# A change to a kernel

A Trainium2 kernel in Tile. Each change is traced through the code before it is run; then its result is given, and at the end why.

## The inputs

From the reference program:

~~~python
D_MODEL = 1024
BATCH = 1
SEQ = 256
DEPTH = 1
HEAD_DIM = 64
N_HEADS_MOBA = 8
N_HEADS_SB = 8
MOBA_WIDTH = N_HEADS_MOBA * HEAD_DIM
SB_WIDTH = N_HEADS_SB * HEAD_DIM
N_BRANCHES = 2
IN_WIDTH = 3 * MOBA_WIDTH + 3 * SB_WIDTH + N_BRANCHES * D_MODEL
MOBA_BLOCK = 256
MOBA_TOPK = 3
MOBA_Q_CHUNK = 16
SB_Q_BLOCK = 128
D_FF = 2816
CONV_WIDTH = 3
REL_BUCKETS = 32
REL_MAX_DIST = 128
NORM_EPS = 1e-6
NEG_INF = -1e30
kernel_name = 'hybrid_moba_stickbreaking_convffn_block'
_drawn_inputs = setup_inputs
def setup_inputs(seed: int = 0) -> dict:
    key = jax.random.key(seed)
    ks = jax.random.split(key, 16)
    f32 = jnp.float32
    nrm = lambda k, shp, sc: jax.random.normal(k, shp, f32) * sc
    return {
        'x': nrm(ks[0], (BATCH, SEQ, D_MODEL), 1.0),
        'c': nrm(ks[1], (BATCH, D_MODEL), 1.0),
        'w_ada': nrm(ks[2], (DEPTH, D_MODEL, 6 * D_MODEL), D_MODEL ** -0.5),
        'b_ada': nrm(ks[3], (DEPTH, 6 * D_MODEL), 0.02),
        'g_mix': 1.0 + nrm(ks[4], (DEPTH, D_MODEL), 0.05),
        'w_in': nrm(ks[5], (DEPTH, D_MODEL, IN_WIDTH), D_MODEL ** -0.5),
        'w_br_moba': nrm(ks[6], (DEPTH, MOBA_WIDTH, D_MODEL), MOBA_WIDTH ** -0.5),
        'w_br_sb': nrm(ks[7], (DEPTH, SB_WIDTH, D_MODEL), SB_WIDTH ** -0.5),
        'w_out': nrm(ks[8], (DEPTH, D_MODEL, D_MODEL), D_MODEL ** -0.5),
        'rel_bias': nrm(ks[9], (N_HEADS_MOBA, REL_BUCKETS), 0.5),
        'g_ffn': 1.0 + nrm(ks[10], (DEPTH, D_MODEL), 0.05),
        'w_up': nrm(ks[11], (DEPTH, D_MODEL, 2 * D_FF), D_MODEL ** -0.5),
        'w_conv': nrm(ks[12], (DEPTH, CONV_WIDTH, 2 * D_FF), CONV_WIDTH ** -0.5),
        'b_conv': nrm(ks[13], (DEPTH, 2 * D_FF), 0.02),
        'w_down': nrm(ks[14], (DEPTH, D_FF, D_MODEL), D_FF ** -0.5),
        'g_final': 1.0 + nrm(ks[15], (D_MODEL,), 0.05),
    }
def setup_inputs(seed=0):
    import zlib
    import numpy as np
    out = dict(_drawn_inputs(seed))
    spreads = {}
    factors = {'b_conv': 4.883}
    for name, (base, spread) in spreads.items():
        noise = np.random.default_rng([zlib.crc32(name.encode()), seed]).standard_normal(out[name].shape)
        drawn = base * np.exp(spread * noise) if base else spread * noise
        out[name] = __import__('jax').numpy.asarray(drawn.astype(out[name].dtype))
    for name, factor in factors.items():
        out[name] = (out[name] * factor).astype(out[name].dtype)
    return out
~~~

## The kernel

This version passes the check below. Parts that the changes do not touch are left out, as marked.

~~~python
import math
from contextlib import ExitStack
import concourse.bass as bass
import concourse.tile as tile
from concourse import mybir
from concourse.masks import make_identity
from concourse._compat import with_exitstack
F32 = mybir.dt.float32
F32R = mybir.dt.float32r
AF = mybir.ActivationFunctionType
ALU = mybir.AluOpType
AX = mybir.AxisListType
PSUM = bass.MemoryType.PSUM
DRAM = bass.MemoryType.DRAM
P = 128
D = 1024
KT = D // P
S = 256
NT = S // P
HD = 64
NH = 8
HW = NH * HD
NHP = NH // 2
DFF = 2816
NF = DFF // P
BUCKETS = 32
MAXD = 128
EPS = 1e-6
NEG = -1e30
def bucket_ranges():
    half = BUCKETS // 2
    def bucket(n):
        if n < half:
            return n
        v = half + int(math.log(n / half) / math.log(MAXD / half) * (BUCKETS - half) + 1e-9)
        return min(v, BUCKETS - 1)
    out = {}
    for n in range(S):
        b = bucket(n)
        lo, hi = out.get(b, (n, n))
        out[b] = (min(lo, n), max(hi, n))
    return out
@with_exitstack
def block_kernel(ctx: ExitStack, tc: tile.TileContext, x, c, w_ada, b_ada, g_mix, w_in, w_br_moba,
# ... lines 45 to 50 left out
    start = ExitStack()
    start.enter_context(tc.manual_schedule())
    const = ctx.enter_context(tc.tile_pool(name="const", bufs=1))
    rawp = ctx.enter_context(tc.tile_pool(name="rawp", bufs=3))
    whp = ctx.enter_context(tc.tile_pool(name="whp", bufs=6))
    wlp = ctx.enter_context(tc.tile_pool(name="wlp", bufs=6))
    adap = ctx.enter_context(tc.tile_pool(name="adap", bufs=2))
    small = ctx.enter_context(tc.tile_pool(name="small", bufs=2))
    mm = ctx.enter_context(tc.tile_pool(name="mm", bufs=3, space=PSUM))
    pp = ctx.enter_context(tc.tile_pool(name="pp", bufs=1, space=PSUM))
    sm = ctx.enter_context(tc.tile_pool(name="sm", bufs=4, space=PSUM))
    dram = ctx.enter_context(tc.tile_pool(name="dram", bufs=1, space=DRAM))
    att_scope, st_scope = ExitStack(), ExitStack()
    attb = att_scope.enter_context(tc.tile_pool(name="attb", bufs=1))
    toep = attb.tile([P, NH, S], F32, tag="gb", name="toep")
    st = st_scope.enter_context(tc.tile_pool(name="st", bufs=1))
    def bank(pool, name):
        return pool.tile([P, 512], F32, tag="bank", name=name)
    def slot(tag, shape, dtype, name):
        return const.tile(shape, dtype, tag=tag, name=name)
    cr = const.tile([KT, P], F32, name="cr")
    nc.sync.dma_start(cr, c.rearrange("o (r p) -> (o r) p", p=P))
    xs = []
    for t in range(NT):
        xt = slot(f"x{t}", [P, D], F32, f"x{t}")
        nc.scalar.dma_start(xt, x[t * P:(t + 1) * P, :])
        xs.append(xt)
    nc.scalar.preload_act_table_set("natural_log_exp_and_others")
    ones = const.tile([P, P], F32, name="ones")
    nc.vector.memset(ones, 1.0)
    neghalf = const.tile([P, 1], F32, name="neghalf")
    nc.vector.memset(neghalf, -0.5)
    ident = const.tile([P, P], F32, name="ident")
    nc.gpsimd.affine_select(ident, ones, pattern=[[1, P]], base=0, channel_multiplier=-1,
                            compare_op=ALU.is_equal, fill=0.0)
    ca = const.tile([P, KT], F32, name="ca")
    ce = const.tile([P, KT], F32, name="ce")
    cps = bank(sm, "cps")
    nc.tensor.transpose(cps[:, :KT], cr, ident[:KT, :KT])
    nc.scalar.activation(ce, cps[:, :KT], AF.Exp, scale=-1.0)
    nc.vector.tensor_scalar(ce, ce, 1.0, None, op0=ALU.add)
    nc.vector.reciprocal(ce, ce)
    nc.vector.tensor_mul(ca, ce, cps[:, :KT])
    cw = const.tile([P, KT, 32], F32, name="cw")
# ... lines 95 to 97 left out
    def warm_up(n):
        for _ in range(n):
            nc.tensor.matmul(warm[:, 0:P], ones, ident, start=True, stop=True)
    warm_up(12)
    def rstd_of(ss, name):
        ms = small.tile([P, 1], F32, tag="ms", name=f"ms_{name}")
        if ss.shape[1] == 2:
            nc.vector.tensor_add(ms, ss[:, 0:1], ss[:, 1:2])
            nc.vector.tensor_scalar(ms, ms, 1.0 / D, EPS, op0=ALU.mult, op1=ALU.add)
        else:
            nc.vector.tensor_scalar(ms, ss, 1.0 / D, EPS, op0=ALU.mult, op1=ALU.add)
        r = small.tile([P, 1], F32, tag="rstd", name=f"rstd_{name}")
        nc.gpsimd.tensor_tensor(r, ms, neghalf, op=ALU.pow)
        return r
    def raw_tile(name):
        return rawp.tile([P, 2048], F32, tag="raw", name=f"raw_{name}")
    def split_hi(t, a, name):
        wh = whp.tile([P, 1024], F32R, tag="wh", name=f"wh_{name}")
        nc.scalar.copy(wh, t[:, a:a + 1024])
        return wh
    def split_lo(t, a, name, wh, eng):
        wl = wlp.tile([P, 1024], F32R, tag="wl", name=f"wl_{name}")
        eng.tensor_sub(wl, t[:, a:a + 1024], wh.bitcast(F32))
        return wl
    def hilo(hi, lo, src_, scale=None):
        if scale is None:
            nc.scalar.copy(hi, src_)
            nc.vector.tensor_sub(lo, src_, hi.bitcast(F32))
        else:
            nc.scalar.activation(hi, src_, AF.Copy, scale=scale)
            nc.vector.scalar_tensor_tensor(lo, src_, scale, hi.bitcast(F32), op0=ALU.mult,
                                           op1=ALU.subtract)
    def hilo2(hi, lo, src_, scale=None):
        if scale is None:
            nc.scalar.copy(hi, src_)
        else:
            nc.scalar.activation(hi, src_, AF.Copy, scale=scale)
        yield 1
        if scale is None:
            nc.vector.tensor_sub(lo, src_, hi.bitcast(F32))
        else:
            nc.vector.scalar_tensor_tensor(lo, src_, scale, hi.bitcast(F32), op0=ALU.mult, op1=ALU.subtract)
    def tiles(*ts):
        def at(k):
            for t in ts:
                if k < t.shape[1]:
                    return t[:, k, :]
                k -= t.shape[1]
        return at
    def mm3(ps, xh, xl, k, t, wh, wl, c0, first, last):
        sl = slice(t * P, (t + 1) * P)
        n = ps.shape[-1]
        for i, (sx, w) in enumerate(((xh, wh), (xh, wl), (xl, wh))):
            nc.tensor.matmul(ps, sx(k)[:, sl], w[:, c0:c0 + n], start=first and i == 0, stop=last and i == 2)
    PAIRS, RAWS = 6, 3
    class Stage:
        def __init__(self, nm, kts, loader, xh, xl, finish, fm=False, half=False):
            self.half, self.cols = half, 256 if half else 512
            self.nm, self.kts, self.loader = nm, kts, loader
            self.xh, self.xl, self.finish = xh, xl, finish
            self.fm = fm
            self.ps = [None] * NT
    class Stream:
        def __init__(self):
            self.units, self.raws = [], []
            self.banks, self.four = 0, False
            self.loaded = self.split_ = self.high = 0
            self.look = lambda u: (u + 2, u + 2)
            self.left, self.w = {}, {}
            self.events = 0
            self.on_pool = ()
        def add(self, st):
            first = len(self.units)
            per, each = 2048 // st.cols, 1024 // st.cols
            for k0 in range(0, st.kts, per):
                n = min(per, st.kts - k0)
                self.raws.append((st, k0, n, len(self.units)))
                for kk in range(0, n, each):
                    self.left[len(self.units)] = NT
                    self.units.append((st, k0 + kk, len(self.raws) - 1, kk))
            return range(first, len(self.units))
        def add_two(self, sts):
            first = len(self.units)
            self.raws.append((sts[0], 0, 8, first))
            for i, st in enumerate(sts):
                self.left[len(self.units)] = NT
                self.units.append((st, 0, len(self.raws) - 1, 4 * i))
            return range(first, first + 2)
        def ahead(self, u):
            while self.loaded < len(self.raws) and self.loaded < RAWS + self.raw_done():
                st, k0, n, _ = self.raws[self.loaded]
                t = raw_tile(f"{st.nm}_{k0}")
                st.loader(t[:, :n * st.cols].rearrange("p (k f) -> p k f", f=st.cols), k0, n)
                self.w[("raw", self.loaded)] = t
                self.loaded += 1
            oldest = min((v for v, l in self.left.items() if l), default=len(self.units))
            last = min(len(self.units), oldest + PAIRS)
            high, low = self.look(u)
            if self.high < last and self.high <= high and self.units[self.high][2] < self.loaded:
                st, k0, ri, kk = self.units[self.high]
                self.w[self.high] = (split_hi(self.w[("raw", ri)], kk * st.cols, f"{st.nm}_{k0}"),)
                self.high += 1
                if high > low:
                    return True
            if self.split_ < self.high and self.split_ <= low:
                st, k0, ri, kk = self.units[self.split_]
                wh = self.w[self.split_][0]
                self.w[self.split_] = wh, split_lo(self.w[("raw", ri)], kk * st.cols, f"{st.nm}_{k0}", wh,
                                                   nc.gpsimd if self.split_ in self.on_pool else nc.vector)
                self.split_ += 1
                return True
            return False
        def raw_done(self):
            return self.units[self.split_][2] if self.split_ < len(self.units) else len(self.raws)
        def bank(self, name):
            self.banks += self.four
            return bank(pp if self.four and self.banks % 4 == 0 else mm, name)
        def mm(self, t, u):
            st, k0, _, _ = self.units[u]
            while self.ahead(u):
                pass
            w = self.w[u]
            if st.half:
                return self.mm_half(u, w)
            if t is None:
                return self.mm_fm(u, w)
            if k0 == 0:
                st.ps[t] = self.bank(f"ps_{st.nm}_{t}")
            for kk in range(2):
                mm3(st.ps[t], st.xh, st.xl, k0 + kk, t, w[0], w[1], kk * 512, k0 + kk == 0, k0 + kk == st.kts - 1)
            self.left[u] -= 1
            if k0 + 2 == st.kts:
                tasks.append([0, st.finish(t, st.ps[t])])
            self.events += 1
            tick()
        def mm_halves(self, us):
            for half in range(2):
                for u in us:
                    while self.ahead(u):
                        pass
                    st, k0, _, _ = self.units[u]
                    if k0 == 0:
                        st.ps[1] = (st.ps[1] or []) + [self.bank(f"ps_{st.nm}_1{half}")]
                    for kk in range(2):
                        mm3(st.ps[1][half][:, 0:256], st.xh, st.xl, k0 + kk, 1, *self.w[u], kk * 512 + half * 256,
                            k0 + kk == 0, k0 + kk == st.kts - 1)
                    if k0 + 2 == st.kts:
                        run(st.finish(1, [p_[:, 0:256] if i == half else None for i, p_ in enumerate(st.ps[1])]))
                    if half:
                        self.left[u] -= 1
                        self.events += 1
                        tick()
        def mm_fm(self, u, w):
            st, k0, _, _ = self.units[u]
            first, last = k0 == 0, k0 + 2 == st.kts
            prods = [(kk, sx, wi) for kk in range(2) for sx, wi in ((st.xh, w[0]), (st.xh, w[1]), (st.xl, w[0]))]
            if first:
                st.ps = [None, None]
            def product(n, f):
                kk, sx, wi = prods[n]
                nc.tensor.matmul(st.ps[f // 2][:, f % 2 * S:(f % 2 + 1) * S],
                                 wi[:, kk * 512 + f * P:kk * 512 + (f + 1) * P], sx(k0 + kk),
                                 start=first and n == 0 and f % 2 == 0, stop=last and n == 5 and f % 2 == 1)
            for half in range(2):
                if first:
                    st.ps[half] = self.bank(f"ps_{st.nm}_{half}")
                if first or last:
                    for n in range(6):
                        for f in (2 * half, 2 * half + 1):
# ... lines 267 to 271 left out
                self.left[u] -= 1
                if last:
                    tasks.append([0, st.finish(None, (half, st.ps[half]))])
                self.events += 1
                tick()
        def mm_half(self, u, w):
            st, k0, _, _ = self.units[u]
            first, last = k0 == 0, k0 + 4 == st.kts
            if first:
                st.ps = self.bank(f"ps_{st.nm}")
            for kk in range(4):
                for n, (sx, wi) in enumerate(((st.xh, w[0]), (st.xh, w[1]), (st.xl, w[0]))):
                    x_, cols = sx(k0 + kk), wi[:, kk * 256:(kk + 1) * 256]
                    for f in range(2):
                        a = slice(f * P, (f + 1) * P)
                        nc.tensor.matmul(st.ps[:, f * S:(f + 1) * S], cols[:, a] if st.fm else x_[:, a],
                                         x_ if st.fm else cols, start=first and kk == n == f == 0,
                                         stop=last and kk == 3 and n == 2 and f == 1)
                if kk % 2:
                    self.left[u] -= 1
                    if last and kk == 3:
                        tasks.append([0, st.finish(None, st.ps)])
                    self.events += 1
                    tick()
    by_hand = [True]
    def pin(ins):
        return ins if by_hand[0] else tc.keep_in_program_order(ins)
    tasks = []
    def tick():
        for task in list(tasks):
            task[0] -= 1
            if task[0] < 0:
                try:
                    task[0] = (next(task[1]) or 1) - 1
                except StopIteration:
                    tasks.remove(task)
    def drain():
        while tasks:
            tick()
    def spawn(gen, delay=0):
        tasks.append([delay, gen])
    stream = Stream()
    def together(us):
        for u in us:
            st_ = stream.units[u][0]
            for t in (None,) if st_.fm or st_.half else range(NT):
                stream.mm(t, u)
    def staggered(us, lag, ends=False):
        us = list(us)
        for i in range(len(us) + lag):
            if ends and i >= lag:
                if i < len(us):
                    stream.mm_halves(us[i - lag:i - lag + 1])
                elif i == len(us):
                    stream.mm_halves(us[i - lag:])
            elif i >= lag:
                stream.mm(1, us[i - lag])
            if i < len(us):
                stream.mm(0, us[i])
    def columns(wv, c0, w=512):
        def loader(dst, k0, n):
            nc.sync.dma_start(dst, wv[k0 * P:(k0 + n) * P, c0:c0 + w].rearrange("(k p) f -> p k f", p=P))
        return loader
    xT = st.tile([P, KT, S], F32, name="xT")
    def square(t):
        sq = slot(f"xn{t}", [P, D], F32, f"sq{t}")
        ss = small.tile([P, 1], F32, tag="ss1", name=f"ss1_{t}")
        nc.scalar.activation(sq, xs[t], AF.Square, accum_out=ss)
        return ss
    def turn(t, ss):
        r = rstd_of(ss, f"n1_{t}")
        for half in range(2):
            sl = slice(half * 512, (half + 1) * 512)
            nc.vector.tensor_scalar(xs[t][:, sl], xs[t][:, sl], r, None, op0=ALU.mult)
        tps = [bank(mm, f"xt{t}{half}") for half in range(2)]
        for j in range(KT):
            nc.tensor.transpose(tps[j // 4][:, j % 4 * P:(j % 4 + 1) * P], xs[t][:, j * P:(j + 1) * P], ident)
        return tps
    def put_xT(t, tps, copy):
        for half in range(2):
            copy(xT[:, 4 * half:4 * half + 4, t * P:(t + 1) * P], tps[half].rearrange("p (a b) -> p a b", a=4))
    hh = slot("hh", [P, KT, S], F32R, "hh")
    hl = slot("hl", [P, KT, S], F32R, "hl")
    rrow = slot("row2", [NH, 512], F32, "rrow")
    rdram = dram.tile([NH, 512], F32, name="rdram")
    trif = slot("trif", [P, P], F32, "trif")
    def bias_rows():
        nc.gpsimd.memset(rrow, NEG)
        for b, (n0, n1) in bucket_ranges().items():
            n = n1 - n0 + 1
            nc.gpsimd.tensor_copy(rrow[:, 255 - n1:256 - n0], rb[:, b:b + 1].to_broadcast([NH, n]))
        nc.gpsimd.dma_start(rdram, rrow)
        nc.gpsimd.affine_select(trif, ones, pattern=[[-1, P]], base=0, channel_multiplier=1,
                                compare_op=ALU.is_ge, fill=0.0)
    def bias_load():
        nc.sync.dma_start(toep, bass.AP(tensor=rdram.tensor, offset=rdram.offset,
                                          ap=[[1, P], [512, NH], [1, S]]))
    onesr = const.tile([P, P], F32R, name="onesr")
    tri = const.tile([P, P], F32R, name="tri")
    QA, KA, VA, QB, KB, VB, GA, GB = 0, 512, 1024, 1536, 2048, 2560, 3072, 4096
# ... lines 372 to 374 left out
    def ada_load(j):
        ads[j] = st.tile([P, 2, KT, P], F32, tag="ada", name=f"ada{j}", bufs=4)
        for i in range(2):
            c0 = i * D + j * P
            nc.sync.dma_start(ads[j][:, i, :, :], w_ada[:, c0:c0 + P].rearrange("(k p) f -> p k f", p=P))
    def win_load(j):
        wws[j] = raw_tile(f"wA{j}")
        nc.sync.dma_start(wws[j][:, :1536], w_in[j * P:(j + 1) * P, QA:QA + 1536])
    def row_sums(j):
        cs = bank(sm, f"cs_{j}")
        for k in range(KT):
            g = slice(k % 4 * 32, k % 4 * 32 + 32)
            nc.tensor.matmul(cs[g, 0:S].rearrange("p (i f) -> p i f", i=2), cw[:, k, :], ads[j][:, :, k, :],
                             start=k < 4, stop=k >= 4)
        row = small.tile([P, S], F32, tag="acc0", name=f"row_{j}")
        nc.vector.tensor_copy(row, cs[:, 0:S])
        return row
    def column_sums(j, row):
        ps = bank(sm, f"h1_{j}")
        for i in range(2):
            nc.tensor.matmul(ps[:, i:i + 1], row[:, i * P:(i + 1) * P], ones[:, 0:1], start=i == 0, stop=i == 1)
        return ps
    def products(j, wp):
        def qk(n, f):
            nc.tensor.matmul(psqk[f // 2][:, f % 2 * S:(f % 2 + 1) * S], wp[0][n == 2][:, f * P:(f + 1) * P],
                             (hh, hl, hh)[n][:, j, :], start=j == 0 and n == 0 and f % 2 == 0,
                             stop=j == KT - 1 and n == 2 and f % 2 == 1)
        def v(n, t):
            nc.tensor.matmul(psv[t], (hh, hl, hh)[n][:, j, t * P:(t + 1) * P], wp[1][n == 2][:, 0:512],
                             start=j == 0 and n == 0, stop=j == KT - 1 and n == 2)
        if j == KT - 1:
            for b in (0, 2, 1, 3):
# ... lines 407 to 422 left out
    def run(gen, n=None):
        while n is None or n > 0:
            if next(gen, gen) is gen:
                return
            n = None if n is None else n - 1
    def modulated(j, ps):
        ab = small.tile([P, 2], F32, tag="ab", name=f"ab_{j}")
        nc.scalar.activation(ab[:, 0:1], ps[:, 1:2], AF.Identity, bias=bg[:, j:j + 1], scale=gmix[:, j:j + 1])
        nc.scalar.activation(ab[:, 1:2], ps[:, 0:1], AF.Identity, bias=vc[:, j:j + 1])
        nc.scalar.activation(hh[:, j, :], xT[:, j, :], AF.Identity, bias=ab[:, 1:2], scale=ab[:, 0:1])
        return ab
    def h_lo(j, ab):
        hf = small.tile([P, 512], F32, tag="hf", name=f"hf_{j}", bufs=3)[:, :S]
        nc.vector.tensor_scalar(hf, xT[:, j, :], ab[:, 0:1], ab[:, 1:2], op0=ALU.mult, op1=ALU.add)
        nc.vector.tensor_sub(hl[:, j, :], hf, hh[:, j, :].bitcast(F32))
# ... lines 438 to 441 left out
    rb = const.tile([NH, BUCKETS], F32, name="rb")
# ... lines 443 to 453 left out
    vc = const.tile([P, 108], F32, name="vc")
    nc.scalar.copy(vc, vps[:, :108])
    b1 = const.tile([P, 48], F32, name="b1")
    nc.vector.tensor_scalar(b1, vc[:, 0:48], 1.0, None, op0=ALU.add)
    gmix, gffn, bconv = vc[:, 48:56], vc[:, 56:64], vc[:, 64:108]
    bg = const.tile([P, KT], F32, name="bg")
# ... lines 460 to 464 left out
    def w_parts(j):
        wh = [whp.tile([P, 1024], F32R, tag="wh", name=f"wh{x_}{j}") for x_ in "AB"]
        wl = [wlp.tile([P, 1024], F32R, tag="wl", name=f"wl{x_}{j}") for x_ in "AB"]
        def hi(i, a, n):
            nc.scalar.copy(wh[i][:, a:a + n], wws[j][:, i * 1024 + a:i * 1024 + a + n])
        def lo(i, a, n):
            nc.vector.tensor_sub(wl[i][:, a:a + n], wws[j][:, i * 1024 + a:i * 1024 + a + n],
                                 wh[i][:, a:a + n].bitcast(F32))
        return list(zip(wh, wl)), hi, lo
# ... lines 474 to 510 left out
    att = att_scope.enter_context(tc.tile_pool(name="att", bufs=1, reuse_waits="tile"))
    aw = att_scope.enter_context(tc.tile_pool(name="aw", bufs=1, reuse_waits="tile"))
    def tokens(tp, n, back):
        tp = tp[:, 0:n * P].rearrange("p (a b) -> p a b", a=n)
        return tp[:, :, ::-1] if back else tp
    class QK:
        def __init__(self):
            self.q, self.k = {}, {}
        def place(self, tile_, at, what, pairs, ps, back=False):
            for i, hp in enumerate(pairs):
                getattr(self, what)[hp] = tile_[:, at + i, :], tile_[:, KT // 2 + at + i, :]
            n = len(pairs)
            yield from hilo2(*(tile_[:, m:m + n, :].rearrange("p a (b c) -> p (a b) c", c=P)
                               for m in (at, KT // 2 + at)), tokens(ps, 2 * n, back), 0.125 if what == "q" else None)
    def v_operand(nm):
        vh = att.tile([P, NT, HW], F32R, tag="vh", name=f"{nm}h")
        vl = att.tile([P, NT, HW], F32R, tag="vl", name=f"{nm}l")
        def put(t, ps):
            yield from hilo2(vh[:, t, :], vl[:, t, :], ps)
        return vh, vl, put
    def pv(ph, pl, vh, vl, hp, oh, ol, nm):
# ... lines 532 to 537 left out
        for i, (v, p_) in enumerate(seq):
            nc.tensor.matmul(o[:, :, P:S], v[:, 1, cols], p_[:, :, S:S + P], start=False, stop=i == 2)
        yield 1
        halves = [(slice(h * HD, (h + 1) * HD), po[h * HD:(h + 1) * HD, h * S:(h + 1) * S]) for h in range(2)]
# ... lines 542 to 546 left out
    def pair_scores(kind, hp, qk, blocks, nm):
        (qh, ql), (kh, kl) = qk.q[hp], qk.k[hp]
        ps = [bank(sm, f"{nm}_{2 * hp + e}") for e in range(2)]
        for q, k, cs in blocks:
            for i, (q_, k_) in enumerate(((qh, kh), (qh, kl), (ql, kh))):
                for e in range(2):
                    rows = slice(e * HD, (e + 1) * HD)
                    a, b = (q_[rows, q], k_[rows, k]) if kind == "q" else (k_[rows, k], q_[rows, q])
                    nc.tensor.matmul(ps[e][:, cs], a, b, start=i == 0, stop=i == 2)
        return ps
    W = S + P
    parts = (slice(0, S), slice(S, W))
    def pair_tile(tag, nm, dtype=F32):
        return aw.tile([P, 2, W], dtype, tag=tag, name=nm, bufs=2 if tag in ("zs", "ph") else 1)
    def moba_pair(hp, qk, v, oh, ol):
# ... lines 562 to 564 left out
        mx = small.tile([P, 4], F32, tag="mx", name=f"mx_{hp}")
        su = small.tile([P, 4], F32, tag="su", name=f"su_{hp}")
        each = [(e, i, cs, slice(2 * e + i, 2 * e + i + 1)) for e in range(2) for i, cs in enumerate(parts)]
        for e, i, cs, m in each:
            nc.vector.tensor_tensor_reduce(sb[:, e, cs], ps[e][:, cs], toep[:, 2 * hp + e, i * P:S], 1.0, NEG, ALU.add,
                                           ALU.max, mx[:, m])
        nc.vector.tensor_scalar(mx, mx, -1.0, None, op0=ALU.mult)
# ... lines 572 to 582 left out
        for e in range(2):
            tp = bank(sm, f"pt_{hp}{e}")
            for i, c0 in enumerate((S, 0, P)):
                nc.tensor.transpose(tp[:, i * P:(i + 1) * P], sb[:, e, c0:c0 + P], ident)
            tps.append([x_[:, e, :].rearrange("p (a b) -> p a b", a=3) for x_ in (ph, pl)] + [tokens(tp, 3, True)])
        yield 1
        for hi, lo, back in tps:
# ... lines 590 to 595 left out
    def past(t):
        d = t.rearrange("p e (a b) -> p e a b", b=P)
        for e in range(2):
            x_ = d[:, e, 0:3:2, :]
            nc.gpsimd.affine_select(x_, x_, pattern=[[0, 2], [1, P]], base=0, channel_multiplier=-1,
                                    compare_op=ALU.is_gt, fill=NEG)
    def stick_pair(hp, qk, v, oh, ol):
# ... lines 603 to 614 left out
        nc.scalar.activation(t, t, AF.Ln, bias=1.0)
        logs.append(hp)
        yield 2
        nc.vector.scalar_tensor_tensor(t, zs, 0.0, t, op0=ALU.max, op1=ALU.add)
        yield 1
        kh_, kl_ = pair_tile("kh", f"lkh_{hp}", F32R), pair_tile("kl", f"lkl_{hp}", F32R)
# ... lines 621 to 625 left out
        for e in range(2):
            for i, r in enumerate((kl_, kh_)):
                nc.tensor.matmul(cu[e], tri, r[:, e, :], start=i == 0, stop=False)
                nc.tensor.matmul(cu[e][:, P:S], onesr, r[:, e, S:W], start=False, stop=i == 1)
        yield 1
        for e in range(2):
            nc.vector.tensor_sub(zs[:, e, :], zs[:, e, :], cu[e])
        yield 1
        nc.scalar.activation(zs, zs, AF.Exp)
        ph, pl = pair_tile("ph", f"ah_{hp}", F32R), pair_tile("pl", f"al_{hp}", F32R)
        nc.scalar.copy(ph, zs)
        yield 2
        nc.vector.tensor_sub(pl, zs, ph.bitcast(F32))
        yield 2
        yield from pv(ph, pl, v[0], v[1], hp, oh, ol, f"s{hp}")
    def heads(kind, qk, v, oh, ol, starts):
        for hp in range(NHP):
            while stream.events < starts[hp]:
                yield 1
            spawn(kind(hp, qk, v, oh, ol))
    def acc_tile(nm):
        if nm == "gtf":
            return ffn.tile([P, D], F32, name="acc_gtf")
        return slot("h2l", [P, 2 * D], F32, "acc_scf")[:, 0:D] if nm == "scf" else slot("row2", [P, D], F32, f"acc_{nm}")
    def ada_part(base, nm, starts, bias=False):
        acc = acc_tile(nm)
        if bias:
            nc.gpsimd.memset(acc, 0.0)
            nc.gpsimd.dma_start(acc[0:1, :], b_ada[:, base:base + D])
        w = []
        def mac(k):
            if k == 0 and not bias:
                nc.vector.tensor_scalar(acc, w[k], ca[:, 0:1], None, op0=ALU.mult)
            else:
                nc.vector.scalar_tensor_tensor(acc, w[k], ca[:, k:k + 1], acc, op0=ALU.mult, op1=ALU.add)
        for k in range(KT):
            while stream.events < starts[k]:
                yield 1
            w.append(adap.tile([P, D], F32, tag="ada", name=f"ada_{nm}{k}"))
            pin(nc.sync.dma_start(w[k], w_ada[k * P:(k + 1) * P, base:base + D]))
            if k:
                mac(k - 1)
        yield 3
        mac(KT - 1)
        return acc
    def bcast_part(base, nm, g, starts):
        acc = yield from ada_part(base, nm, starts, True)
        parts = [adap.tile([P, D], F32R, tag="ada", name=f"bc_{nm}{i}") for i in range(2)]
        hilo(parts[0], parts[1], acc)
        yield 1
        for i in range(2):
            ps = bank(sm, f"bc_{nm}{i}")
            for n, part in enumerate(parts):
                nc.tensor.matmul(ps, onesr, part[:, i * 512:(i + 1) * 512], start=n == 0, stop=n == 1)
            yield 1
            nc.scalar.copy(g[:, i * 512:(i + 1) * 512], ps)
    gt_m = slot("row1", [P, D], F32, "gt_m")
    ab2 = const.tile([P, 2, KT], F32, name="ab2")
    def modulation(starts):
# ... lines 685 to 707 left out
        for m in range(n + 2):
            while stream.events < (starts[m] if m < n else starts[n - 1] + 3 * (m - n + 1)):
                yield 1
            if m > 1:
                i, k = divmod(m - 2, KT)
                if k == 0 and i:
                    acc[i] = acc_tile(parts_[i][0])
                    nc.vector.tensor_scalar(acc[i], w[m - 2], ca[:, 0:1], None, op0=ALU.mult)
                else:
                    nc.vector.scalar_tensor_tensor(acc[i], w[m - 2], ca[:, k:k + 1], acc[i], op0=ALU.mult, op1=ALU.add)
                if k == KT - 1:
                    spawn(finish(i), 2)
            if m < n:
                i, k = divmod(m, KT)
                w[m] = adap.tile([P, D], F32, tag="ada", name=f"ada_{parts_[i][0]}{k}")
                nc.sync.dma_start(w[m], w_ada[k * P:(k + 1) * P, parts_[i][1] * D:(parts_[i][1] + 1) * D])
    gates = {}
    def gate_put(g, q):
        def put(t, ps):
            if g not in gates:
                gates[g] = att.tile([P, KT, S], F32, tag=("ga", "gc")[g], name=f"gate{g}")
            gt = gates[g][:, 2 * q:2 * q + 2, :].rearrange("p a b -> p (a b)")
            if g == 0:
                nc.scalar.activation(gt, ps, AF.Tanh, scale=0.5)
            else:
                nc.scalar.copy(gt, ps)
                while len(logs) < NHP:
                    yield 1
                pin(nc.scalar.activation(gt, gt, AF.Tanh, scale=0.5))
            yield 1
# ... lines 738 to 740 left out
    va, vb = v_operand("va"), None
    ta = [slot(s_, [P, KT, S], F32R, f"{x_}a") for x_, s_ in (("q", "h2h"), ("k", "h2l"))]
    qk_puts = [[qka.place(ta[0], 2 * i, "q", (2 * i, 2 * i + 1), psqk[i], True),
                qka.place(ta[1], 2 * i, "k", (2 * i, 2 * i + 1), psqk[2 + i])] for i in range(2)]
# ... lines 745 to 747 left out
    for t in range(NT):
        spawn(va[2](t, psv[t]), 2)
    oah, oal = (slot(f"x{i}", [P, NHP, S], F32R, f"oa{i}") for i in range(2))
    obh, obl = (slot(f"xn{i}", [P, NHP, S], F32R, f"ob{i}") for i in range(2))
    tb = {}
    def pairs_put(p0, what):
        def put(t, ps):
            if p0 not in tb:
                tb[p0] = (attb.tile([P, KT, S], F32R, tag="gb", name="qk01") if p0 == 0
                          else slot("h2h", [P, KT, S], F32R, "qk23"))
            yield from qkb.place(tb[p0], 0 if what == "q" else 2, what, (p0, p0 + 1), ps)
        return put
    vbs = []
    def vb_put(i):
        def put(t, ps):
            if not vbs:
                vbs.extend(v_operand("vb"))
            vh, vl = (x_[:, :, i * 256:(i + 1) * 256] for x_ in vbs[:2])
            yield from hilo2(vh, vl, ps.rearrange("p (a b) -> p a b", a=NT))
        return put
    def front(nm, c0, put, fm=True):
        return [stream.add(Stage(nm, KT, columns(w_in, c0, 256), tiles(hh), tiles(hl), put, fm=fm, half=True))]
    units = []
    for q in range(4):
        units += front(f"ga{q}", GA + q * 256, gate_put(0, q))
    for p0 in (0, 2):
        for what, c0 in (("q", QB), ("k", KB)):
            units += front(f"{what}b{p0}", c0 + p0 * P, pairs_put(p0, what))
    for i in range(2):
        units += front(f"vb{i}", VB + i * 256, vb_put(i), False)
    for q in range(4):
        units += front(f"gb{q}", GB + q * 256, gate_put(1, q))
    zh = slot("hh", [P, KT, S], F32R, "zh")
    zl = slot("hl", [P, KT, S], F32R, "zl")
    def gated(g, q, ps):
        gt = gates[g][:, 2 * q:2 * q + 2, :]
        nc.vector.scalar_tensor_tensor(gt, gt, 1.0, ps.rearrange("p (a b) -> p a b", a=2), op0=ALU.add, op1=ALU.mult)
        return gt
    def ya_put(q):
        def put(t, ps):
            gated(0, q, ps)
            yield 1
        return put
    def yb_put(q):
        def put(t, ps):
            g1, g0 = gated(1, q, ps), gates[0][:, 2 * q:2 * q + 2, :]
            nc.vector.tensor_add(g0, g0, g1)
            yield from hilo2(zh[:, 2 * q:2 * q + 2, :], zl[:, 2 * q:2 * q + 2, :], g0, 0.5)
        return put
    xr, xn = [None] * NT, [None] * NT
    ss2 = [small.tile([P, 2], F32, tag="ss2", name=f"ss2_{t}") for t in range(NT)]
    h2 = []
    def residual(t, ps, sl, row, ss, e):
        nc.vector.tensor_mul(e, ps, row[:, sl])
        nc.vector.tensor_add(xr[t][:, sl], xr[t][:, sl], e)
        nc.scalar.activation(e, xr[t][:, sl], AF.Square, accum_out=ss)
    def out_put(i):
        def put(t, ps):
            with tc.high_priority(offset=0):
                if i == 0:
                    xn[t] = slot(f"xn{t}", [P, D], F32, f"xn{t}")
                sl = slice(i * 512, (i + 1) * 512)
                residual(t, ps, sl, gt_m, ss2[t][:, i:i + 1], xn[t][:, sl])
            if i == 0:
                return
            if not h2:
                h2.extend(slot(n, [P, KT, S], F32R, f"{n}_") for n in ("h2h", "h2l"))
            with tc.high_priority(offset=200):
                r = rstd_of(ss2[t], f"n2_{t}")
                for half in range(2):
                    sl = slice(half * 512, (half + 1) * 512)
                    nc.vector.tensor_scalar(xn[t][:, sl], xr[t][:, sl], r, None, op0=ALU.mult)
            yield 2
            tsl = slice(t * P, (t + 1) * P)
            tp = []
            for half in range(2):
                tp.append(bank(sm, f"h2t{t}{half}"))
                for a in range(4):
                    j = half * 4 + a
                    with tc.high_priority(offset=400):
                        nc.tensor.transpose(tp[half][:, a * P:(a + 1) * P], xn[t][:, j * P:(j + 1) * P], ident)
            for half in range(2):
                with tc.high_priority(offset=0):
                    hf = small.tile([P, 4, P], F32, tag="hf", name=f"h2f{t}{half}", bufs=3)
                    for a in range(4):
                        j = half * 4 + a
                        s_ = tp[half][:, a * P:(a + 1) * P]
                        if a % 2:
                            nc.vector.tensor_scalar(hf[:, a, :], s_, ab2[:, 0, j:j + 1], ab2[:, 1, j:j + 1],
                                                    op0=ALU.mult, op1=ALU.add)
                        else:
                            nc.scalar.activation(hf[:, a, :], s_, AF.Identity, bias=ab2[:, 1, j:j + 1],
                                                 scale=ab2[:, 0, j:j + 1])
                    s4 = slice(half * 4, half * 4 + 4)
                    hilo(h2[0][:, s4, tsl], h2[1][:, s4, tsl], hf)
        return put
    def h2_at(i):
        return lambda k: h2[i][:, k, :]
    def two_columns(wv, c0):
        loads = [columns(wv, c0 + i * 256, 256) for i in range(2)]
        def loader(dst, k0, n):
            for i in range(2):
                loads[i](dst[:, 4 * i:4 * i + 4, :], 0, 4)
        return loader
    y_units = [stream.add_two([Stage(f"{nm}{q + i}", NHP, two_columns(wb, q * 256), tiles(o[0]), tiles(o[1]), put(q + i),
                                     fm=True, half=True) for i in range(2)])
               for nm, wb, o, put in (("ya", w_br_moba, (oah, oal), ya_put), ("yb", w_br_sb, (obh, obl), yb_put))
               for q in (0, 2)]
    out_units = [stream.add(Stage(f"out{i}", KT, columns(w_out, i * 512), tiles(zh), tiles(zl), out_put(i)))
                 for i in range(2)]
    def up_loader(g):
        def loader(dst, k0, n):
            for part in range(2):
                c0 = part * DFF + g * 256
                nc.sync.dma_start(dst[:, :, part * 256:(part + 1) * 256],
                                  w_up[k0 * P:(k0 + n) * P, c0:c0 + 256].rearrange("(k p) f -> p k f", p=P))
        return loader
    def up_put(g):
        ue, cv = [None] * NT, [None] * 2
        def put(t, ps):
            if t is not None:
                ue[t] = ffn.tile([P, 512], F32, tag="ue", name=f"ue{g}_{t}", bufs=2)
                nc.scalar.copy(ue[t], ps)
                if t == 0:
                    return
                yield 1
            for part in range(2) if t is not None else ps[:1]:
                cv[part] = ct = ffn.tile([P, 2, S], F32, tag="cv", name=f"cv{g}{part}", bufs=4)
                if t is None:
                    tp = ps[1]
                else:
                    tp = bank(sm, f"ut{g}{part}")
                    for b in range(2):
                        for tt in range(NT):
                            nc.tensor.transpose(tp[:, b * S + tt * P:b * S + (tt + 1) * P],
                                                ue[tt][:, part * 256 + b * P:part * 256 + (b + 1) * P], ident)
                for b in range(2):
                    fb = part * NF + 2 * g + b
                    nc.scalar.activation(ct[:, b, :], tp[:, b * S:(b + 1) * S], AF.Identity,
                                         bias=bconv[:, fb:fb + 1], scale=wc[:, 88 + fb:89 + fb])
                yield 1 if t is None else 6
                for b in range(2):
                    fb = part * NF + 2 * g + b
                    for d in (1, 2):
                        nc.vector.scalar_tensor_tensor(ct[:, b, d:], tp[:, b * S:(b + 1) * S - d],
                                                       wc[:, (2 - d) * 44 + fb:(2 - d) * 44 + fb + 1], ct[:, b, d:],
                                                       op0=ALU.mult, op1=ALU.add)
                if part == 0:
                    if t is None:
                        return
                    yield 1
            nc.scalar.activation(cv[1], cv[1], AF.Gelu_apprx_tanh)
            yield 1
            nc.vector.tensor_mul(cv[0], cv[0], cv[1])
            i, k = (0, 2 * g) if 2 * g < KT else (1, 2 * g - KT)
            nc.scalar.copy(ah[i][:, k:k + 2, :], cv[0])
            yield 1
            nc.vector.tensor_sub(al[i][:, k:k + 2, :], cv[0], ah[i][:, k:k + 2, :].bitcast(F32))
        return put
    def stacked(ts):
        def at(k):
            return ts[0][:, k, :] if k < KT else ts[1][:, k - KT, :]
        return at
    ah, al, ss3 = [], [], []
    up_units = [stream.add(Stage(f"up{g}", KT, up_loader(g), h2_at(0), h2_at(1), up_put(g), fm=g > 0))
                for g in range(NF // 2)]
    def down_put(i):
        def part(t, ps, a, w):
            col = a // 256 - (a > 0)
            e = small.tile([P, 512], F32, tag="hf", name=f"fy{t}{a}", bufs=3)[:, :w]
            sl = slice(a, a + w)
            residual(t, ps, sl, gt_f, ss3[t][:, col:col + 1], e)
            if a == 0:
                yo[t] = slot(f"xn{t}", [P, D], F32, f"yo{t}")
            if col < 2:
                nc.vector.tensor_mul(yo[t][:, sl], xr[t][:, sl], gfin[:, sl])
                ms = small.tile([P, 1], F32, tag=f"ms3{col}", name=f"ms3_{t}{col}")
            else:
                ms = small.tile([P, 1], F32, tag="ms", name=f"ms3_{t}{col}")
            nc.vector.tensor_scalar(ms, ss3[t][:, col:col + 1], 1.0 / D, pre[t] if col else EPS, op0=ALU.mult, op1=ALU.add)
            pre[t] = ms
            if col < 2:
                return
            rs = small.tile([P, 1], F32, tag="rstd", name=f"rstd_n3_{t}")
            nc.gpsimd.tensor_tensor(rs, ms, neghalf, op=ALU.pow)
            nc.vector.tensor_mul(yo[t][:, sl], xr[t][:, sl], gfin[:, sl])
            nc.scalar.mul(yo[t][:, 0:CUT], yo[t][:, 0:CUT], rs)
            nc.sync.dma_start(out[t * P:(t + 1) * P, 0:CUT], yo[t][:, 0:CUT])
            nc.vector.tensor_scalar(yo[t][:, CUT:], yo[t][:, CUT:], rs, None, op0=ALU.mult)
            nc.scalar.dma_start(out[t * P:(t + 1) * P, CUT:], yo[t][:, CUT:])
        def put(t, ps):
            if i == 0:
                part(t, ps, 0, 512)
            else:
                for b, p_ in enumerate(ps if t else (ps[:, 0:256], ps[:, 256:512])):
                    if p_ is not None:
                        part(t, p_, 512 + b * 256, 256)
            yield 1
        return put
    CUT = 448
    pre = [None] * NT
    yo = [None] * NT
    down_units = [stream.add(Stage(f"down{i}", NF, columns(w_down, i * 512), stacked(ah), stacked(al), down_put(i)))
                  for i in range(2)]
    stream.on_pool = up_units[0][0:2]
    stream.look = lambda u: (min(u + 3, 2 * u + 1), min(u + 2, 2 * u))
    while stream.ahead(0):
        pass
    for put in stream_ready:
        run(put)
    spawn(modulation([3 + int(2.6 * i) for i in range(3 * KT)]))
    spawn(heads(moba_pair, qka, va, oah, oal, [2 + 5 * hp for hp in range(NHP)]))
    spawn(heads(stick_pair, qkb, vbs, obh, obl, [26, 32, 38, 44]))
    for us in units:
        together(us)
    for us in y_units:
        together(us)
    for t in range(NT):
        xr[t] = slot(f"x{t}", [P, D], F32, f"xr{t}")
        nc.sync.dma_start(xr[t], x[t * P:(t + 1) * P, :])
    start.close()
    by_hand[0] = False
    stream.look = lambda u: (u + 2, u + 2)
    stream.four = True
    staggered([u for us in out_units for u in us], 4)
    att_scope.close()
    ffn = ctx.enter_context(tc.tile_pool(name="ffn", bufs=1))
    wcr = [slot("trif", [88, P], F32, "wcr0"), slot("vr", [44, P], F32, "wcr1")]
    wcf = w_conv.rearrange("k (r p) -> (k r) p", p=P)
    nc.gpsimd.dma_start(wcr[0], wcf[0:88])
    nc.gpsimd.dma_start(wcr[1], wcf[88:132])
    for l_, n in ((ah, "hh"), (al, "hl")):
        l_.append(slot(n, [P, KT, S], F32R, f"{n}_a0"))
        l_.append(ffn.tile([P, NF - KT, S], F32R, name=f"{n}_a1"))
    staggered(up_units[0], 4)
    wps = bank(sm, "wps")
    nc.tensor.transpose(wps[:, 0:88], wcr[0], ident[:88, :88])
    nc.tensor.transpose(wps[:, 88:132], wcr[1], ident[:44, :44])
    wc = const.tile([P, 132], F32, name="wc")
    nc.vector.tensor_copy(wc, wps[:, 0:132])
    gt_f = slot("row2", [P, D], F32, "gt_f")
    e0 = stream.events
    spawn(bcast_part(5 * D, "gtf", gt_f, [e0 + 6 * i for i in range(KT)]))
    for us in up_units[1:]:
        together(us)
    gfin = slot("row1", [P, D], F32, "gfin")
    nc.gpsimd.dma_start(gfin, bass.AP(tensor=g_final.tensor, offset=g_final.offset, ap=[[0, P], [1, D]]))
    ss3.extend(small.tile([P, 3], F32, tag="ss3", name=f"ss3_{t}") for t in range(NT))
    together(down_units[0])
    staggered(down_units[1], 4, ends=True)
    drain()
_INS = ['x', 'c', 'w_ada', 'b_ada', 'g_mix', 'w_in', 'w_br_moba', 'w_br_sb', 'w_out', 'rel_bias', 'g_ffn',
        'w_up', 'w_conv', 'b_conv', 'w_down', 'g_final']
_OUTS = [((1, 256, 1024), 'float32')]
def kernel(**inputs):
    import numpy as _np
    import concourse.bacc as _bacc
    import concourse.tile as _tile
    from concourse import mybir as _mybir
    from concourse.bass_utils import run_bass_kernel_spmd as _run
    nc = _bacc.Bacc("TRN2", target_bir_lowering=False, num_devices=1)
    arrays, args = {}, []
    for name in _INS:
        a = _np.ascontiguousarray(inputs[name])
        arrays[f"in_{name}_dram"] = a
        args.append(nc.dram_tensor(f"in_{name}_dram", a.shape, _mybir.dt.from_np(a.dtype), kind="ExternalInput").ap())
    for i, (shape, dtype) in enumerate(_OUTS):
        dt = _mybir.dt.from_np(_np.dtype(dtype))
        args.append(nc.dram_tensor(f"out_{i}_dram", shape, dt, kind="ExternalOutput").ap())
    with _tile.TileContext(nc) as tc:
        block_kernel(tc, *args)
    r = _run(nc, [arrays], core_ids=[0])
    got = tuple(r.results[0][f"out_{i}_dram"] for i in range(len(_OUTS)))
    return got[0]
~~~

## The check

Each version is built for the chip and then run in the instruction-level simulator with its race detector on. The run must end, and the outputs must be finite and agree with the reference within bounds. A version can fail by a data race, a semaphore race, a deadlock, NaN or inf, wrong values, a read of memory that it has not written, or a refusal by the build. The simulator fills memory that was never written with NaN and refuses most reads of bytes that still belong to an earlier tile. Tile gives a tile its slot at its first write; tiles of one tag take their slots in the order in which the code first writes them, while other ready work may be reordered; a deadlock over slots is found when the kernel is built.

## Change 1, to the kernel above

~~~diff
--- before.py
+++ after.py
@@ -112,11 +112,11 @@
     def raw_tile(name):
         return rawp.tile([P, 2048], F32, tag="raw", name=f"raw_{name}")
     def split_hi(t, a, name):
-        wh = whp.tile([P, 1024], F32R, tag="wh", name=f"wh_{name}")
+        wh = pair_of(whp, "wh", f"wh_{name}")
         nc.scalar.copy(wh, t[:, a:a + 1024])
         return wh
     def split_lo(t, a, name, wh, eng):
-        wl = wlp.tile([P, 1024], F32R, tag="wl", name=f"wl_{name}")
+        wl = pair_of(wlp, "wl", f"wl_{name}")
         eng.tensor_sub(wl, t[:, a:a + 1024], wh.bitcast(F32))
         return wl
     def hilo(hi, lo, src_, scale=None):
@@ -149,7 +149,12 @@
         n = ps.shape[-1]
         for i, (sx, w) in enumerate(((xh, wh), (xh, wl), (xl, wh))):
             nc.tensor.matmul(ps, sx(k)[:, sl], w[:, c0:c0 + n], start=first and i == 0, stop=last and i == 2)
-    PAIRS, RAWS = 6, 3
+    RAWS = 3
+    extra = []
+    def pair_of(own, tag, name):
+        taken[tag] = (taken[tag] + 1) % 8 if extra else 0
+        return (extra[0] if taken[tag] > 6 or extra and not taken[tag] else own).tile([P, 1024], F32R, tag=tag, name=name)
+    taken = {"wh": 0, "wl": 0}
     class Stage:
         def __init__(self, nm, kts, loader, xh, xl, finish, fm=False, half=False):
             self.half, self.cols = half, 256 if half else 512
@@ -191,7 +196,7 @@
                 self.w[("raw", self.loaded)] = t
                 self.loaded += 1
             oldest = min((v for v, l in self.left.items() if l), default=len(self.units))
-            last = min(len(self.units), oldest + PAIRS)
+            last = min(len(self.units), oldest + (8 if extra else 6))
             high, low = self.look(u)
             if self.high < last and self.high <= high and self.units[self.high][2] < self.loaded:
                 st, k0, ri, kk = self.units[self.high]
@@ -316,9 +321,11 @@
             st_ = stream.units[u][0]
             for t in (None,) if st_.fm or st_.half else range(NT):
                 stream.mm(t, u)
-    def staggered(us, lag, ends=False):
+    def staggered(us, lag, ends=False, hook=None):
         us = list(us)
         for i in range(len(us) + lag):
+            if hook and i == hook[0]:
+                hook[1]()
             if ends and i >= lag:
                 if i < len(us):
                     stream.mm_halves(us[i - lag:i - lag + 1])
@@ -645,7 +652,7 @@
             spawn(kind(hp, qk, v, oh, ol))
     def acc_tile(nm):
         if nm == "gtf":
-            return ffn.tile([P, D], F32, name="acc_gtf")
+            return slot("row1", [P, D], F32, "acc_gtf")
         return slot("h2l", [P, 2 * D], F32, "acc_scf")[:, 0:D] if nm == "scf" else slot("row2", [P, D], F32, f"acc_{nm}")
     def ada_part(base, nm, starts, bias=False):
         acc = acc_tile(nm)
@@ -866,7 +873,7 @@
         ue, cv = [None] * NT, [None] * 2
         def put(t, ps):
             if t is not None:
-                ue[t] = ffn.tile([P, 512], F32, tag="ue", name=f"ue{g}_{t}", bufs=2)
+                ue[t] = small.tile([P, 512], F32, tag="hf", name=f"ue{g}_{t}", bufs=3)
                 nc.scalar.copy(ue[t], ps)
                 if t == 0:
                     return
@@ -909,7 +916,7 @@
             return ts[0][:, k, :] if k < KT else ts[1][:, k - KT, :]
         return at
     ah, al, ss3 = [], [], []
-    up_units = [stream.add(Stage(f"up{g}", KT, up_loader(g), h2_at(0), h2_at(1), up_put(g), fm=g > 0))
+    up_units = [stream.add(Stage(f"up{g}", KT, up_loader(g), h2_at(0), h2_at(1), up_put(g), fm=g > 1))
                 for g in range(NF // 2)]
     def down_put(i):
         def part(t, ps, a, w):
@@ -949,7 +956,6 @@
     yo = [None] * NT
     down_units = [stream.add(Stage(f"down{i}", NF, columns(w_down, i * 512), stacked(ah), stacked(al), down_put(i)))
                   for i in range(2)]
-    stream.on_pool = up_units[0][0:2]
     stream.look = lambda u: (min(u + 3, 2 * u + 1), min(u + 2, 2 * u))
     while stream.ahead(0):
         pass
@@ -969,26 +975,29 @@
     by_hand[0] = False
     stream.look = lambda u: (u + 2, u + 2)
     stream.four = True
-    staggered([u for us in out_units for u in us], 4)
-    att_scope.close()
-    ffn = ctx.enter_context(tc.tile_pool(name="ffn", bufs=1))
     wcr = [slot("trif", [88, P], F32, "wcr0"), slot("vr", [44, P], F32, "wcr1")]
     wcf = w_conv.rearrange("k (r p) -> (k r) p", p=P)
     nc.gpsimd.dma_start(wcr[0], wcf[0:88])
     nc.gpsimd.dma_start(wcr[1], wcf[88:132])
-    for l_, n in ((ah, "hh"), (al, "hl")):
-        l_.append(slot(n, [P, KT, S], F32R, f"{n}_a0"))
-        l_.append(ffn.tile([P, NF - KT, S], F32R, name=f"{n}_a1"))
-    staggered(up_units[0], 4)
     wps = bank(sm, "wps")
     nc.tensor.transpose(wps[:, 0:88], wcr[0], ident[:88, :88])
     nc.tensor.transpose(wps[:, 88:132], wcr[1], ident[:44, :44])
     wc = const.tile([P, 132], F32, name="wc")
     nc.vector.tensor_copy(wc, wps[:, 0:132])
+    ffn = None
+    def after_attention():
+        nonlocal ffn
+        att_scope.close()
+        ffn = ctx.enter_context(tc.tile_pool(name="ffn", bufs=1))
+        extra.append(ctx.enter_context(tc.tile_pool(name="wx", bufs=2)))
+        for l_, n in ((ah, "hh"), (al, "hl")):
+            l_.append(slot(n, [P, KT, S], F32R, f"{n}_a0"))
+            l_.append(ffn.tile([P, NF - KT, S], F32R, name=f"{n}_a1"))
+    staggered([u for us in out_units + up_units[0:2] for u in us], 5, hook=(4, after_attention))
     gt_f = slot("row2", [P, D], F32, "gt_f")
     e0 = stream.events
     spawn(bcast_part(5 * D, "gtf", gt_f, [e0 + 6 * i for i in range(KT)]))
-    for us in up_units[1:]:
+    for us in up_units[2:]:
         together(us)
     gfin = slot("row1", [P, D], F32, "gfin")
     nc.gpsimd.dma_start(gfin, bass.AP(tensor=g_final.tensor, offset=g_final.offset, ap=[[0, P], [1, D]]))
~~~

### Trace

1. The diff, hunk by hunk.
 - `split_hi`, `split_lo`: tiles come from `pair_of`; tags `wh`, `wl`.
 - `PAIRS` is removed; `extra`, `pair_of` and `taken` are added.
 - `ahead`: the window is 8 units once `extra` is filled, else 6.
 - `staggered`: gains `hook`.
 - `acc_tile("gtf")`: moves from `ffn` to const tag `row1`.
 - `ue`: moves from `ffn` tag `ue` to `small` tag `hf`, three slots.
 - `up_units`: `fm=g > 1`, so up1 becomes token-major like up0.
 - `on_pool` assignment removed.
 - Tail: the `wcr`/`wps`/`wc` block moves before the out products; `after_attention` closes the attention pools and opens `ffn` and `wx`; out0, out1, up0 and up1 run in one `staggered` call with lag 5.

2. `pair_of`. With `extra` empty, `taken` stays 0 and `own` is chosen. Once it is filled, the counter runs 1..7, 0: six tiles from `own`, two from `extra[0]`. `wx` has `bufs=2` per tag, so the cycle is 8 slots. Shape and dtype are unchanged. This closes on the expression itself.

3. Transition of the pairs. Each `Stage` with 8 k-tiles and 512 columns makes 2 raws and 4 units. Call the units us0..us15: out0 is us0-3, out1 us4-7, up0 us8-11, up1 us12-15.
 At i=3, oldest is us0, so the window ends at us5: six own slots are full. The hook runs at i=4. Then `mm(0, us4)` looks to us6, and `taken` becomes 1, so us6 wants the own slot of us0, whose `mm(1, us0)` is emitted only at i=5.
 Can that lock? `mm(0, us4)` and `mm(1, us0)` do not read us6, so they can run and release us0; after that the us6 copy has a slot. us7 to us11 repeat this with unit u-6. us12 and us13 take the extra slots, and us14 takes the slot of us6, which is done. No printed cycle is found.

4. Space. The attention pools close before `ffn` and `wx` open. Their printed tags: attb 8192; vh, vl, ga, gc 4096+4096+8192+8192 = 24576; aw with two zs, two ph, pl, kh, kl at 3072 each = 21504; together at least 54272 bytes. After them: two `_a1` tiles of 14336 = 28672, four `cv` of 2048 = 8192, `wx` 16384; together 53248. The other pools do not grow: `ue` is 2048 bytes, the size of the `hf` slot. The total fits where the attention tiles were.

5. Early close of the attention pools. Do any tasks still touch `gates`? The last `yb_put` task writes its high part in its first tick and its low part one tick later, after `mm(0, us0)`. The hook at i=4 comes four events into the out products, so those gate reads are already emitted. Modulation is partly left out; its printed loop writes no attention tile.

6. `row1`. `gt_m` is last read in `residual` of out1, t=1. `acc_gtf` is first written by `bcast_part`, spawned after the staggered call. `gfin` follows after 9 groups of 8 events, against starts up to `e0 + 42`. The three tiles of the tag do not overlap in code order.

7. `wc` and `ffn`. `wc` is written before any `up_put` reads it, and the transposes write PSUM from F32 SBUF operands. `ffn = None` makes a local of the kernel that `nonlocal` rebinds at i=4, before `up_put` uses `ffn.tile`. Both close.

8. The merged run: who writes `h2` before up0 reads it? In the old code `staggered(out_units, 4)` ended before `staggered(up_units[0], 4)` began. Now up0 follows out1 in the same list, so ticks must be counted.
 `stream.mm` emits its matmuls first, then `tasks.append([0, st.finish(...)])` if `k0 + 2 == st.kts`, then `tick()`. In an iteration `mm(1, us[i - lag])` comes before `mm(0, us[i])`.
 - i=7: `mm(1, us2)`, then `mm(0, us7)`. out1, t=0 is complete; its task is appended, and the tick runs the first part of `out_put(1)`: residual, `h2.extend(...)`, the normalisation, then `yield 2`. `(next(task[1]) or 1) - 1` sets the counter to 1.
 - i=8: `mm(1, us3)`; its tick brings the counter to 0, and `task[0] < 0` is false.
 - i=8: `mm(0, us8)`. us8 is up0, k0=0. It emits matmuls on `st.xh(k)[:, sl]`, that is `h2[0][:, 0, 0:128]`, and on `h2[1]`. Only after them does its tick bring the counter to -1 and run the transposes and `hilo(h2[0][:, s4, tsl], h2[1][:, s4, tsl], hf)`.
 So the first up0 matmuls are emitted before any instruction has written the `h2h_` and `h2l_` tiles.

9. Could another line write them first? The tiles come from `slot(n, [P, KT, S], F32R, f"{n}_")` inside `out_put`, and only the `hilo` after `yield 2` writes them. The matmuls name the new tile, so bytes left under the same tags by `ta`, `qk23` or `acc_scf` do not serve it. `high_priority` alters priority, but the dependencies follow the traced order, in which the read comes first and no producer exists. Nothing ticks between `mm(1, us3)` and the matmuls of `mm(0, us8)`: `ahead` does not tick, and the hook fires only at i=4.

10. The same for t=1. `mm(1, us7)` is at i=12 (counter 1), `mm(0, us12)` brings 0, and at i=13 `mm(1, us8)` emits its reads of `h2[...][:, 0:2, 128:256]` before its tick writes them. So the second token half is early as well. With the old lag and two calls, four t=1 events of out1 lay between out1's t=0 finish and the first up0 matmul, and four t=0 events of up0 lay before its t=1 reads; both counts exceed two.

11. `hf` with `ue`. The `ue0_0` tile is written at i=11, between the h2f tiles of t=0 and those of t=1, and lives until up0's t=1 finish at i=16; `ue1_0` comes at i=15. Three slots hold `ue0_0`, `ue1_0` and one more. When `ue0_1` comes at i=16, the h2f tiles have had their last reads emitted. This closes for the printed users.

12. Weighing. The pair transition, the space and the slot reuse close. The certain fault is the read of `h2` in `mm(0, us8)`, two ticks too early, on every schedule since it is fixed in code order. The tile has no write, and so no slot, at that read. Forecast: a read of memory never written, met at the first up0 matmul. A slot cycle, or a refusal to build that read, is the less likely form.

Verdict before the run: it reads memory that it has not written, or goes out of bounds (chance of passing: 4 in 100).

### Result

The version read memory that it had not written, or went out of bounds.

~~~text
RuntimeError: Attempt to read data for sbuf tensor h2h__2645 (id: 327) accessed memory that's potentially conflicting with
  - qk23_1501 (line 70, id: 200)
~~~

## Trying a fix

Steps 8 to 10 found this: h2h__2645 (id 327) is the tile read by `mm(0, us8)`, and qk23_1501 (line 70, id 200) is the earlier tile of tag `h2h` whose bytes lie there. The repair tried here writes each token half one tick after normalisation.

~~~diff
--- before.py
+++ after.py
@@ -825,5 +825,5 @@
                     sl = slice(half * 512, (half + 1) * 512)
                     nc.vector.tensor_scalar(xn[t][:, sl], xr[t][:, sl], r, None, op0=ALU.mult)
-            yield 2
+            yield 1
             tsl = slice(t * P, (t + 1) * P)
             tp = []
~~~

The counter is now 0 after normalisation. The tick of `mm(1, us3)` writes half 0 before `mm(0, us8)` reads it, and the tick of `mm(0, us12)` writes half 1 before `mm(1, us8)`. `ab2` is needed earlier; its finish is left out but likely done. A possible hidden fault is tag `hf`: `ue1_1` must wait for `ue0_0`, whose last transposes are traced later. No cycle is found, since `ut10` first reads `ue1_0`. Chance of passing: 72 in 100.

The patched version passed the check.

The run confirms the count: with `yield 1` each half of `h2` is written in code order before its reader, and the forecast's `hf` and `ab2` risks did not show; the forecast guessed at the left-out `finish` for `ab2`. The patched version was not run on a chip. The patch cures the fault and keeps the merged run. It gives up one tick between the normalisation and its transposes.

## Why change 1 failed

What decides is in the code. `Stream.mm` emits its matmuls before `tick()`, and `yield 2` costs two ticks, so a matmul cannot read what its own tick writes. Before the change, the two calls with lag 4 put four events in each gap. On a chip the matmuls would multiply earlier bytes, so values would be wrong; not run.

The trace in hindsight. The forecast was right, and by the real cause. Step 8 decided it and step 9 excluded another writer; step 10's early t=1 reads recount correctly but are not in the message.

Step 11 is false in "lives until up0's t=1 finish at i=16": `ue0_0` is read again by the part 1 transposes, eight ticks after that finish. `ue1_1` comes four ticks after it, at i=20, as the fourth live `ue` tile for three slots. The patched version keeps these counts and passed, so they make no build deadlock there.

Step 12's "two ticks too early" is miscounted: the tick of `mm(1, us3)` had run, so by step 8's own count the read came one tick too early, and taking one tick from the yield was enough.

To carry over. When a change brings a reader closer to the delayed task that writes its operand, as the merging of two staggered loops does here, count the ticks between the task's spawn and the first matmul that reads its output, for each part of the output that is written on its own. The write must be emitted before that read.
